# A change to a kernel

A Trainium2 kernel in raw Bass. Each change is traced through the code before it is run; then its result is given, and at the end why.

## The inputs

From the reference program:

~~~python
D_MODEL = 1024
BATCH = 1
SEQ = 1024
DEPTH = 1
D_MIX = D_MODEL
SB_HEAD_DIM = 64
D_SB = D_MIX // 2
SB_HEADS = D_SB // SB_HEAD_DIM
BLOCK_Q = 128
D_LRU = D_MIX // 4
LRU_BLOCKS = 4
LRU_BLOCK = D_LRU // LRU_BLOCKS
LRU_CONV_WIDTH = 4
LRU_C = 8.0
D_CONF = D_MIX // 4
CONF_CONV_WIDTH = 31
D_IN = 3 * D_SB + 2 * D_LRU + 2 * D_CONF
N_GROUPS = 4
EXPERTS_PER_GROUP = 8
N_EXPERTS = N_GROUPS * EXPERTS_PER_GROUP
TOP_K_FINE = 2
D_EXPERT = D_MODEL // 2
MOE_BLOCK = 256
EPS = 1e-6
DEPTH_2 = 2
GRID_W = 64
CTX_LEN = 256
DEEPNORM_ALPHA = (2 * DEPTH_2) ** 0.25
DEEPNORM_BETA = (8 * DEPTH_2) ** -0.25
LN_EPS = 1e-6
N_EVEN = (DEPTH_2 + 1) // 2
N_ODD = DEPTH_2 // 2
GLA_HEADS = 4
GLA_DK = 64
GLA_DV = 128
GLA_QK_W = GLA_HEADS * GLA_DK
GLA_V_W = GLA_HEADS * GLA_DV
GLA_GATE_RANK = 16
GLA_TAU = 16.0
GLA_CHUNK = 64
MLA_HEADS = 8
MLA_NOPE = 64
MLA_ROPE = 32
MLA_V = 64
MLA_Q_RANK = 256
MLA_KV_RANK = 128
MLA_V_W = MLA_HEADS * MLA_V
MLA_SCALE = (MLA_NOPE + MLA_ROPE) ** -0.5
def setup_inputs(seed=0):
    out = dict(first_inputs(seed))
    for name, value in second_inputs(seed + 1).items():
        if name != "x":
            out[name + "_2"] = value
    return out
def setup_inputs(seed=0):
    import zlib
    import numpy as np
    out = dict(_drawn_inputs(seed))
    spreads = {}
    factors = {'k_norm_g': 2.785,
     'lru_ba': 8.0,
     'lru_bx': 6.201,
     'conf_ln_b': 4.255,
     'conf_pw_b': 2.903,
     'ctx_2': 8.0,
     'c_ctx_2': 4.153,
     'ada_b_2': 5.148,
     'gla_b_2': 8.0,
     'gla_norm_g_2': 8.0,
     'mla_q_norm_g_2': 8.0,
     'mla_w_uq_2': 6.905,
     'mla_kv_norm_g_2': 8.0,
     'sgu_b_2': 4.841}
    for name, (base, spread) in spreads.items():
        noise = np.random.default_rng([zlib.crc32(name.encode()), seed]).standard_normal(out[name].shape)
        drawn = base * np.exp(spread * noise) if base else spread * noise
        out[name] = jnp.asarray(drawn.astype(out[name].dtype))
    for name, factor in factors.items():
        out[name] = (out[name] * factor).astype(out[name].dtype)
    return out
~~~

## The kernel

This version passes the check below. Parts that the changes do not touch are left out, as marked.

~~~python
from contextlib import ExitStack
import concourse.bass as bass
from concourse import mybir
F32 = mybir.dt.float32
F32R = mybir.dt.float32r
I32 = mybir.dt.int32
U32 = mybir.dt.uint32
ALU = mybir.AluOpType
ACT = mybir.ActivationFunctionType
AX = mybir.AxisListType.X
ADD, SUB, MUL, MAX, MIN = ALU.add, ALU.subtract, ALU.mult, ALU.max, ALU.min
EPS = 1e-6
# ... lines 13 to 16 left out
    def up(self, *key):
        self.n += self.step
        assert not Signal.settled or self.count[key] == self.n, (self.sem, key)
        self.count[key] = self.n
        return self.sem, self.step
    def at(self, *key):
        return self.sem, self.count[key] if Signal.settled else self.count.get(key, 0)
# ... lines 24 to 26 left out
    def up(self, *key):
        return self.base.up(self.stage, *key)
    def at(self, *key):
        return self.base.at(self.stage, *key)
# ... lines 31 to 42 left out
    def wait_ge(self, sem, value):
        if value > self.had.get(id(sem), 0):
            self.had[id(sem)] = value
            self.e.wait_ge(sem, value)
    def then(self, ins, sig, *key):
        ins.then_inc(*sig.up(*key))
        self.wait_ge(*sig.at(*key))
class Ring:
    def __init__(self, banks):
        self.banks, self.bank, self.before, self.empty = banks, {}, {}, {}
        self.start()
    def start(self):
        self.at, self.held = {}, {}
    def take(self, key, order):
        n = self.at.get(order, 0)
        self.at[order] = n + 1
        return self.take_bank(key, order[n % len(order)])
    def take_bank(self, key, b):
        self.bank[key] = b
        self.before[key] = self.held.get(b)
        self.held[b] = key
        return self.banks[b]
    def ps(self, *key):
        return self.banks[self.bank[key]]
# ... lines 67 to 74 left out
NT = 8
D = 1024
# ... lines 77 to 118 left out
def build(nc, A, out):
    constants_at = {}
    at = 0
# ... lines 122 to 126 left out
    NC = at
    ctx = ExitStack()
    with ctx:
        MEM = ctx.enter_context(nc.sbuf_tensor("mem", [128, 401 * K4 // 2], F32))
        mem_at = nc.sbuf_base - 401 * K4 * 2
        CS = ctx.enter_context(nc.sbuf_tensor("cst", [128, NC - 256], F32))
        SM = ctx.enter_context(nc.sbuf_tensor("small", [128, 534], F32))
        PSM = ctx.enter_context(nc.psum_tensor("psm", [128, 8, 512], F32))
        PB = Ring([PSM[:, i, :] for i in range(8)])
# ... lines 136 to 140 left out
        def load(name):
            return sig(name, 16)
        def mem(kb, shape, p=128):
            n = 1
            for s in shape:
                n *= s
            o = round(kb * K4)
            ap = MEM[0:p, o:o + n]
            if len(shape) == 2:
                ap = ap.rearrange("p (a b) -> p a b", a=shape[0])
            if len(shape) == 3:
                ap = ap.rearrange("p (a b c) -> p a b c", a=shape[0], b=shape[1])
            return ap
# ... lines 154 to 159 left out
        def cst(name):
            o, n = constants_at[name]
            return CS[:, o:o + n]
# ... lines 163 to 168 left out
        def mm(p, o, l, r, start, stop):
            return p.e.matmul(o, l, r, start=start, stop=stop, skip_group_check=True)
# ... lines 171 to 174 left out
        ALL = (0, 1, 2, 3, 4, 5, 6, 7)
        def take(p, *key, order=ALL):
            ps = PB.take(key, order)
            for count in PB.emptied(*key):
                p.wait_ge(*count)
            return ps
# ... lines 181 to 190 left out
        epsc = small(1)
        LN_EXP = "natural_log_exp_and_others"
        def rsqrt(p, o, src, n, s, *key):
            p.then(p.e.activation(o, src, ACT.Ln, scale=1.0 / n, bias=epsc[0:o.shape[0], 0:1]), s, "ln", *key)
            return p.e.activation(o, o, ACT.Exp, scale=-0.5)
        X = mem(0, [NT, D])
        W0, W1, W2 = 64, 80, 96
        TB = 184.5
        xs = A["x"][0].rearrange("(t p) d -> p t d", p=128)
        class Pieces:
# ... lines 201 to 224 left out
            def fetch(self, p, i, *first):
                kb, srcs, R, n = self.pieces[i]
                for count in first:
                    p.wait_ge(*count)
                if self.prior[i] in self.free:
                    p.wait_ge(*self.free[self.prior[i]])
                for j, (src, o, m) in enumerate(srcs):
                    p.e.dma_start(mem(kb + 8, [R, n])[:, :, o:o + m], src).then_inc(*self.loads[kb].up(self.name, i, j))
            def frees(self, i, count):
                self.free[i] = count
            def landed(self, i):
                kb, srcs, _, _ = self.pieces[i]
                return self.loads[kb].at(self.name, i, len(srcs) - 1)
            def split_scalar(self, p, i):
                kb, _, R, n = self.pieces[i]
                w = R // 2 * n
                p.wait_ge(*self.landed(i))
                for q in range(2):
                    h, _ = self.halves(kb, w, q)
                    p.e.activation(h, mem(kb + 8, [R * n])[:, w * q:w * q + w], ACT.Copy).then_inc(*self.hi_done.up(i, q))
            def split_vector(self, p, i):
                kb, _, R, n = self.pieces[i]
                w = R // 2 * n
                p.wait_ge(*self.landed(i))
                for q in range(2):
                    h, l = self.halves(kb, w, q)
                    p.wait_ge(*self.hi_done.at(i, q))
                    p.e.tensor_tensor(l, mem(kb + 8, [R * n])[:, w * q:w * q + w], h.bitcast(F32), SUB
                                      ).then_inc(*self.lo_done.up(i, q))
        slot_in = {kb: load(f"slot{kb}_in") for kb in (64, 72, 80, 88, 96, 104, 112, 128, 144, 147, 160)}
        def piece(kb, src, col, n=256):
            return kb, [(src[:, :, col:col + n], 0, n)], 8, n
        def wide(k0, k1, src, col):
# ... lines 258 to 265 stand in the diff
        bnb = small(24)
        mv = small(16)
        mvv = mv.rearrange("p (t k) -> p t k", k=2)
        rs8 = small(8)
        nb8 = small(8)
        sq8 = small(8)
        def bn_row(p, s, i, src, *key):
# ... lines 273 to 275 left out
            p.e.bn_aggr(mvv[:, i, :], b).then_inc(*s.up("mv", i, *key))
        class Turned:
            def __init__(self, name, n, get, center, dst, scale, shift, at=range(112, 144, 4)):
                self.n, self.get, self.center, self.dst, self.scale, self.shift, self.name = n, get, center, dst, scale, shift, name
                self.tmp = [mem(at[i], [D]) for i in range(n)]
                self.pe, self.act, self.dve = sig(name + "_turned"), sig(name + "_act"), sig(name + "_dve")
            def all_there(self):
# ... lines 283 to 343 stand in the diff
                    if self.shift is None:
                        o = p.e.activation(h, src, ACT.Copy, scale=self.scale[:, c:c + 1])
                    else:
                        if c % 2:
                            p.wait_ge(*self.dve.at("mod", q, c))
                        else:
                            p.then(p.e.activation(src, src, ACT.Identity, scale=self.scale[:, c:c + 1], bias=self.shift[:, c:c + 1]),
                                   self.act, "mod", q, c)
                        o = p.e.activation(h, src, ACT.Copy)
                    o.then_inc(*self.act.up("hi", q, c))
            def mod_vector(self, p, q, c, m):
# ... lines 355 to 363 stand in the diff
                        self.mod_vector(p, q, c, m)
                    p.wait_ge(*self.act.at("hi", q, c))
                    if self.shift is None:
                        o = p.e.scalar_tensor_tensor(l, src, self.scale[:, c:c + 1], h.bitcast(F32), MUL, SUB)
                    else:
# ... lines 369 to 375 stand in the diff
        rows = mem(150, [256])
        ct = small(94)
        ctv = ct.rearrange("p (j r) -> p j r", j=2)
        XRP = mem(160, [2, 1027])
        XG = mem(168.25, [2, 1024])
        UP = mem(176.25, [2, 1054])
        gw = mem(TB + 12, [4, 128])
        CSQ = [small(1), small(1)]
        CDB, CLG, CLB, CPB, LCW, LCB, LBA, LBX, LAM, ONG = 31, 32, 33, 34, 35, 39, 40, 41, 42, 43
# ... lines 385 to 395 stand in the diff
            p.e.dma_start(rows[0:31, :], A["conf_dw_w"][0]).then_inc(*columns_in.up("dw"))
            for r, nm in enumerate(("conf_dw_b", "conf_ln_g", "conf_ln_b", "conf_pw_b")):
                p.e.dma_start(rows[31 + r:32 + r, :], A[nm]).then_inc(*columns_in.up(nm))
            p.e.dma_start(rows[35:39, :], A["lru_conv_w"][0]).then_inc(*columns_in.up("cw"))
            for r, nm in enumerate(("lru_conv_b", "lru_ba", "lru_bx", "lru_lambda")):
                p.e.dma_start(rows[39 + r:40 + r, :], A[nm]).then_inc(*columns_in.up(nm))
            p.e.dma_start(rows[43:47, :], A["out_norm_g"][0].rearrange("(m n) -> m n", m=4)).then_inc(*columns_in.up("all"))
            p.e.memset(XRP[:, :, 0:3], 0.0).then_inc(*pro_pool.up("xr"))
            p.e.memset(UP[:, :, 0:30], 0.0).then_inc(*pro_pool.up("up"))
            p.then(p.e.memset(gw, 0.0), pro_pool, "gw")
            for gi, nm in enumerate(("lru_wa", "lru_wx")):
# ... lines 407 to 443 stand in the diff
        YC = mem(176.25, [2, 1024])
        w_in = A["w_in"][0].rearrange("(p c) n -> p c n", c=8)
        conf_w = [(kb, [(w_in[:, :, 2048 + 128 * j:2176 + 128 * j], 0, 128),
                        (w_in[:, :, 2304 + 128 * j:2432 + 128 * j], 128, 128)], 8, 256) for j, kb in ((0, W0), (1, W1))]
        WI = Pieces("w_in", conf_w + [piece(W0, w_in, 1536), piece(W1, w_in, 1792)] +
                    [piece((W0, W1)[q % 2], w_in, 256 * q) for q in range(4)] + wide(W2, W0, w_in, 1024), slot_in)
        in_pe, in_act, in_dve = sig("in_pe"), sig("in_act"), sig("in_dve")
# ... lines 451 to 518 stand in the diff
                        p.wait_ge(*in_pe.at("p1", j, half))
# ... lines 520 to 547 stand in the diff
                p.wait_ge(*in_pe.at("qs", 15))
# ... lines 549 to 555 stand in the diff
                p.wait_ge(*in_dve.at("qk", k - 2))
            rsqrt(p, rb[k % 2], PB.ps("qs", k), 64, in_act, "r", k).then_inc(*in_act.up("r", k))
            PB.frees(("qs", k), in_act.at("ln", "r", k))
        def project_vector(p, lru, conf):
# ... lines 560 to 574 stand in the diff
                        p.wait_ge(*in_pe.at("p1", j, half))
# ... lines 576 to 604 stand in the diff
            p.wait_ge(*in_dve.at("gk"))
            p.e.scalar_tensor_tensor(QK[:, e, 512 * half:512 * half + 512], PB.ps("qk", k), CSQ[e // 4][:, 0:1], rb[k % 2],
                                     MUL, MUL).then_inc(*in_dve.up("qk", k))
            PB.frees(("qk", k), in_dve.at("qk", k))
        la8, la8n, lt1, lt2 = small(2), small(2), small(2), small(2)
        LX = [mem(W2, [1024]), mem(W2 + 4, [1024])]
        LA, LI, LTM = mem(W2 + 8, [1024]), mem(W2 + 12, [1024]), mem(TB + 14, [512])
        def lru_tensor(p):
            yield
            yield
            for j in range(2):
# ... lines 616 to 626 stand in the diff
            p.then(p.e.activation(lt1, ctv[:, :, LAM], ACT.Abs), lru_act, "abs")
            p.then(p.e.activation(lt1, lt1, ACT.Exp, scale=-1.0), lru_act, "exp")
            p.e.activation(lt1, lt1, ACT.Ln, bias=1.0).then_inc(*lru_act.up("sp"))
            yield
            yield
            for j in range(2):
                LT = XRP[:, j, 0:1024]
                for half in range(2):
                    for g, (dst, b) in enumerate(((LA, LBA), (LI, LBX))):
                        p.wait_ge(*lru_pe.at("g", j, half, g))
                        if j:
                            p.wait_ge(*lru_dve.at("y", 0))
# ... lines 639 to 659 stand in the diff
            p.wait_ge(*lru_act.at("sp"))
            p.then(p.e.tensor_tensor(lt1, lt1, lt2, ADD), lru_dve, "sp")
            p.e.tensor_scalar(la8n, lt1, 8.0, None, MUL).then_inc(*lru_dve.up("lan"))
            p.e.tensor_scalar(la8, lt1, -8.0, None, MUL).then_inc(*lru_dve.up("la"))
            p.wait_ge(*pro_pool.at("xr"))
            for j in range(2):
                p.wait_ge(*in_dve.at("xr", 1, 1))
                p.then(p.e.tensor_scalar(LX[j], XRP[:, j, 3:1027], tap(j, LCW + 3), tap(j, LCB), MUL, ADD), lru_dve, "c3", j)
                for i in range(3):
                    o = p.e.scalar_tensor_tensor(LX[j], XRP[:, j, i:i + 1024], tap(j, LCW + i), LX[j], MUL, ADD)
                    if i < 2:
                        p.then(o, lru_dve, "c", j, i)
                o.then_inc(*lru_dve.up("x", j))
# ... lines 673 to 685 stand in the diff
                p.then(p.e.tensor_tensor(LT, LT, LI, MUL), lru_dve, "ui", j)
                p.then(p.e.tensor_tensor(LT, LT, LX[j], MUL), lru_dve, "u", j)
                yield
                p.wait_ge(*lru_act.at("a", j))
# ... lines 690 to 696 stand in the diff
        def conf_tensor(p):
            for _ in range(62):
                yield
            for half in range(2):
# ... lines 701 to 709 left out
                p.wait_ge(*conf_act.at("sq", half, 1))
# ... lines 711 to 724 left out
        def conf_scalar(p):
            for _ in range(62):
                yield
            for half in range(2):
# ... lines 729 to 731 left out
                for j in range(2):
# ... lines 733 to 735 left out
                    p.e.activation(CQ[:, j, :], CA[:, j, s0], ACT.Square).then_inc(*conf_act.up("sq", half, j))
# ... lines 737 to 739 left out
                rsqrt(p, CR, PB.ps("cs", half), 256, conf_act, "r", half).then_inc(*conf_act.up("r", half))
# ... lines 741 to 748 left out
                for j in range(2):
                    yield
                    p.wait_ge(*conf_pe.at("pw", half, j))
                    p.e.activation(YC[:, j, s0], PB.ps("cw", half, j), ACT.Identity, bias=tap(j, CPB)
                                   ).then_inc(*conf_act.up("y", half, j))
                    PB.frees(("cw", half, j), conf_act.at("y", half, j))
# ... lines 755 to 763 stand in the diff
                    d = p.e.scalar_tensor_tensor(CA[:, j, :], UP[:, j, i:i + 1024], tap(j, i), CA[:, j, :], MUL, ADD)
# ... lines 765 to 814 left out
        def attention_sync(p):
# ... lines 816 to 819 left out
            for i in range(NT):
                if i == 6:
                    p.wait_ge(*wo_dve.at(5))
                p.e.dma_start(X[:, i, :], xs[:, i, :]).then_inc(*x_in[i].up("again"))
        def steps_tensor(p):
            p.wait_ge(*at_act.at("step"))
            for i in range(NT + 1):
                if i < NT:
                    ps = take_bank(p, i % 4, "dv", i)
                    p.wait_ge(*in_dve.at("v", i))
# ... lines 830 to 851 left out
        def keys_tensor(p, s):
            hp, qt = ITEMS[s]
            n = 128 * qt + 128
            for c in range(1 + qt // 4):
                k, w = CHUNK.index((s, c)), min(512, n - 512 * c)
                if s == 0:
                    p.wait_ge(*in_dve.at("qk", 15))
# ... lines 859 to 893 left out
        def turn_left_copy(p, s):
            hp, qt = ITEMS[s]
            G = s // 2
            for b in range(1 + qt // 2):
# ... lines 898 to 901 left out
                elif G == 0:
                    p.wait_ge(*in_pe.at("v", 7))
# ... lines 904 to 1147 left out
        LT = mem(60, [512])
# ... lines 1149 to 1158 left out
            p.then(p.e.tensor_tensor(sq8, mvv[:, :, 0], mvv[:, :, 0], MUL), n2_dve, "sq")
            p.e.tensor_tensor(sq8, sq8, mvv[:, :, 1], ADD).then_inc(*n2_dve.up("ms"))
# ... lines 1161 to 1246 left out
            p.then(p.e.tensor_tensor(o, o, iota, ADD), rt_dve, "at", *key)
# ... lines 1248 to 1282 left out
            p.then(e.tensor_tensor(G1, s2, wg_, MUL), rt_dve, "g1")
# ... lines 1284 to 1303 left out
            p.then(e.tensor_scalar(OV, PO, float(CAP), None, ALU.is_ge), rt_dve, "over")
# ... lines 1305 to 1435 left out
        def turn_tensor(p, n):
            k = n % 2
            p.wait_ge(*rows_in[k].at(n))
            for q in range(2):
                ps = take_bank(p, q, "x", n, q)
                for c in range(4):
                    last = p.e.transpose(ps[:, 128 * c:128 * c + 128], XGB[k][:, 4 * q + c::8], cst("ident"))
                last.then_inc(*moe_pe.up("x", n, q))
# ... lines 1444 to 1705 left out
        for key in ("l0", "c0", "l1"):
# ... lines 1707 to 1715 left out
        HC = two_rows(64, 192, 256)
        HL = two_rows(32, 0, T)
# ... lines 1718 to 1743 left out
                p.e.tensor_scalar(SCL[key], SCL[key], 1.0, None, ADD).then_inc(*ev_dve.up("scale", key))
# ... lines 1745 to 1774 left out
        for n_, key in enumerate(plain):
# ... lines 1776 to 1817 left out
        def by_tokens_tensor(p, name, i, w, row):
            src, nrm, t0 = (HC, nC, 128 * row) if row < 2 else (HL, nL, 128 * (row - 2))
# ... lines 1820 to 1905 left out
        for src, gain, nj, chunks in ((CKV.unsqueeze(1), kvc, 1, ((0, 256), (256, 512), (768, 512))), (CQL, qnc, 2, ((0, 512), (512, 512)))):
# ... lines 1907 to 1991 left out
        def decays_scalar(p, u):
            tau, k = u // 2, u % 2
            GB, QM, KM, QE, KD, E1, E2, DC = SETS[k]
            bias = gbc[:, 2 * k + tau:2 * k + tau + 1]
# ... lines 1996 to 2019 left out
        def decays_vector(p, u):
            tau, k = u // 2, u % 2
            GB, QM, KM, QE, KD, E1, E2, DC = SETS[k]
            bias = gbc[:, 2 * k + tau:2 * k + tau + 1]
# ... lines 2024 to 2061 left out
        def gla_tensor(p):
            run(decays_tensor(p, 0), 100)
            for u, tau, k in UNITS:
# ... lines 2065 to 2080 left out
                order = state_order(k)
# ... lines 2082 to 2151 left out
        def gla_vector(p):
# ... lines 2153 to 2159 left out
            for u, tau, k in UNITS:
                DC = SETS[k][7]
                ahead = decays_vector(p, u + 1) if u < 3 else iter(())
                order = state_order(k)
# ... lines 2164 to 2166 left out
                p.e.tensor_copy(SS[:, order[0], :], PB.ps("s0", u)[:, 0:128]).then_inc(*gl_dve.up("s", u, 0))
# ... lines 2168 to 2291 left out
                p.e.activation(MV[:, i, :], PB.ps("mv", i), ACT.Copy).then_inc(*up_act.up("mv", i))
# ... lines 2293 to 2330 left out
                p.e.tensor_copy(MV[:, i, :], PB.ps("mv", i)).then_inc(*up_dve.up("mv", i))
# ... lines 2332 to 2469 left out
        class Post:
# ... lines 2471 to 2487 left out
            def split_scalar(self, p):
                self.before(p)
                y, w = self.parts
                for j in range(8):
                    p.e.activation(y.hi[j], self.tile(j), ACT.Copy).then_inc(*self.act.up("y", j))
                for j in range(8):
                    p.wait_ge(*self.w_in[j // 4].at())
                    p.e.activation(w.hi[j], self.W[:, j, :], ACT.Copy).then_inc(*self.act.up("w", j))
            def split_vector(self, p):
                self.before(p)
                y, w = self.parts
                for j in range(8):
                    p.wait_ge(*self.act.at("y", j))
                    p.e.tensor_tensor(y.lo[j], self.tile(j), y.hi[j].bitcast(F32), SUB).then_inc(*self.dve.up("y", j))
                for j in range(8):
                    p.wait_ge(*self.w_in[j // 4].at())
                    p.wait_ge(*self.act.at("w", j))
                    p.e.tensor_tensor(w.lo[j], self.W[:, j, :], w.hi[j].bitcast(F32), SUB).then_inc(*self.dve.up("w", j))
# ... lines 2506 to 2548 left out
                    p.e.scalar_tensor_tensor(nb8[:, i:i + 1], mvv[:, i, 0:1], -1.0, rs8[:, i:i + 1], MUL, MUL).then_inc(*self.dve.up("nb", i))
# ... lines 2550 to 2660 left out
        def odd_scalar(p):
# ... lines 2662 to 2697 left out
            for i in range(4):
                for part in range(2):
                    p.wait_ge(*od_pe.at("ab", i, part))
                    p.e.activation(AB.hi[2 * i + part], PB.ps("ab", i, part), ACT.Copy).then_inc(*od_act.up("ab", i, part))
                if i == 1:
                    WD.split_scalar(p, 11)
        def odd_vector(p):
# ... lines 2705 to 2714 left out
            for i in range(8):
                p.wait_ge(*od_act.at("v", i))
                for g_ in range(4):
                    n_ = 4 * i + g_
                    p.then(p.e.bn_stats(VST[:, n_, :], VT[:, i, 128 * g_:128 * g_ + 128]), od_dve, "bn", n_)
                    p.e.bn_aggr(VMV[:, n_, :], VST[:, n_, :]).then_inc(*od_dve.up("mv", n_))
                if i == 5:
                    WD.split_vector(p, 2)
            for n, (name, j0) in enumerate(CHANNELS):
# ... lines 2724 to 2730 left out
                for j, half in JH:
                    k = 2 * (j0 + j) + half
                    if name == "f" and half:
# ... lines 2734 to 2740 left out
                        p.e.tensor_tensor(FO[:, j0 + j, 1:512], FA[j], back, SUB).then_inc(*od_dve.up("f", j0 + j))
# ... lines 2742 to 2767 left out
            for i in range(4):
                for part in range(2):
                    p.wait_ge(*od_act.at("ab", i, part))
                    p.e.tensor_tensor(AB.lo[2 * i + part], PB.ps("ab", i, part), AB.hi[2 * i + part].bitcast(F32), SUB
                                      ).then_inc(*od_dve.up("ab", i, part))
# ... lines 2773 to 2782 left out
        def out_of_dft(p, g_):
# ... lines 2784 to 2788 left out
            p.e.tensor_tensor(MINUS[g_], PLUS[g_], PB.ps("dft", g_, 1), SUB).then_inc(*od_dve.up("minus", g_))
# ... lines 2790 to 2801 left out
        def out_sync(p):
            for i in range(NT):
                p.wait_ge(*post1.pool.at("x", i))
                p.e.dma_start(od[:, i, :], X[:, i, :]).then_inc(*out_done.up(i))
# ... lines 2806 to 2813 left out
        def sync(e):
# ... lines 2815 to 2826 left out
            post1.sync(p)
# ... lines 2828 to 2835 stand in the diff
            w_out_tensor(p)
# ... lines 2837 to 2850 left out
        def scalar(e):
            p = On(e)
            norm1_scalar(p)
            conf = conf_scalar(p)
# ... lines 2855 to 2867 left out
            post0.split_scalar(p)
            post0.scalar(p)
            odd_scalar(p)
            p.e.preload_act_table_set(LN_EXP)
# ... lines 2872 to 2878 stand in the diff
            attention_vector(p, conf)
# ... lines 2880 to 2935 left out
~~~

## The check

Each version is built for the chip and then run in the instruction-level simulator with its race detector on. The run must end, and the outputs must be finite and agree with the reference within bounds. A version can fail by a data race, a semaphore race, a deadlock, NaN or inf, wrong values, a read of memory that it has not written, or a refusal by the build. The simulator fills memory that was never written with NaN and refuses most reads of bytes that still belong to an earlier tile.

## Change 1, to the kernel above

~~~diff
--- before.py
+++ after.py
@@ -258,8 +258,8 @@
             return [(kb, [(src[:, 4 * q:4 * q + 4, col:col + 512], 0, 512)], 4, 512) for q, kb in enumerate((k0, k1))]
         def joined(a, b):
             return Two(a.hi + b.hi, a.lo + b.lo)
-        def proj3(p, key, w, col, src, t0, m=128, n=512):
-            ps = take(p, *key)
+        def proj3(p, key, w, col, src, t0, m=128, n=512, order=ALL):
+            ps = take(p, *key, order=order)
             for c in range(8):
                 last = mm3(p, ps[0:m, 0:n], w, src, c, slice(col, col + m), slice(t0, t0 + n), c == 0, c == 7)
             return last
@@ -283,61 +283,65 @@
                 return self.dve.at("lo", (self.n + 3) // 4 - 1, 7)
             def half_there(self, q):
                 return self.dve.at("lo", q, 7)
-            def stats_vector(self, p, arrived):
-                n = self.n
-                for i in range(n):
+            def part(self, q):
+                return range(self.n) if q is None else range(4 * q, min(4 * q + 4, self.n))
+            def stats_vector(self, p, arrived, q=None):
+                for i in self.part(q):
                     for count in arrived(i):
                         p.wait_ge(*count)
                     bn_row(p, self.dve, i, self.get(i))
-                p.wait_ge(*self.dve.at("mv", n - 1))
+                self.mean_square_vector(p, q)
+            def mean_square_vector(self, p, q=None):
+                a, b = self.part(q)[0], self.part(q)[-1] + 1
+                p.wait_ge(*self.dve.at("mv", b - 1))
                 if not self.center:
-                    p.then(p.e.tensor_tensor(sq8[:, 0:n], mvv[:, 0:n, 0], mvv[:, 0:n, 0], MUL), self.dve, "sq")
-                    p.e.tensor_tensor(sq8[:, 0:n], sq8[:, 0:n], mvv[:, 0:n, 1], ADD).then_inc(*self.dve.up("ms"))
-            def stats_scalar(self, p):
-                n = self.n
+                    p.then(p.e.tensor_tensor(sq8[:, a:b], mvv[:, a:b, 0], mvv[:, a:b, 0], MUL), self.dve, "sq", q)
+                    p.e.tensor_tensor(sq8[:, a:b], sq8[:, a:b], mvv[:, a:b, 1], ADD).then_inc(*self.dve.up("ms", q))
+            def stats_scalar(self, p, q=None):
+                a, b = self.part(q)[0], self.part(q)[-1] + 1
                 if not self.center:
-                    p.wait_ge(*self.dve.at("ms"))
-                    src = sq8[:, 0:n]
+                    p.wait_ge(*self.dve.at("ms", q))
+                    src = sq8[:, a:b]
                 else:
-                    p.wait_ge(*self.dve.at("mv", n - 1))
-                    src = mvv[:, 0:n, 1]
-                rsqrt(p, rs8[:, 0:n], src, 1, self.act, "rs").then_inc(*self.act.up("rs"))
-            def center_vector(self, p):
-                n = self.n
-                p.wait_ge(*self.act.at("rs"))
-                p.e.scalar_tensor_tensor(nb8[:, 0:n], mvv[:, 0:n, 0], -1.0, rs8[:, 0:n], MUL, MUL).then_inc(*self.dve.up("nb"))
-            def norm_vector(self, p):
+                    p.wait_ge(*self.dve.at("mv", b - 1))
+                    src = mvv[:, a:b, 1]
+                rsqrt(p, rs8[:, a:b], src, 1, self.act, "rs", q).then_inc(*self.act.up("rs", q))
+            def center_vector(self, p, q=None):
+                a, b = self.part(q)[0], self.part(q)[-1] + 1
+                p.wait_ge(*self.act.at("rs", q))
+                p.e.scalar_tensor_tensor(nb8[:, a:b], mvv[:, a:b, 0], -1.0, rs8[:, a:b], MUL, MUL).then_inc(*self.dve.up("nb", q))
+            def norm_vector(self, p, q=None):
                 if self.center:
-                    p.wait_ge(*self.dve.at("nb"))
-                p.wait_ge(*self.act.at("rs"))
-                for i in range(1, self.n, 2):
+                    p.wait_ge(*self.dve.at("nb", q))
+                p.wait_ge(*self.act.at("rs", q))
+                for i in self.part(q)[1::2]:
                     if self.center:
                         o = p.e.tensor_scalar(self.tmp[i], self.get(i), rs8[:, i:i + 1], nb8[:, i:i + 1], MUL, ADD)
                     else:
                         o = p.e.tensor_scalar(self.tmp[i], self.get(i), rs8[:, i:i + 1], None, MUL)
                     o.then_inc(*self.dve.up("norm", i))
-            def norm_scalar(self, p):
+            def norm_scalar(self, p, q=None):
                 if self.center:
-                    p.wait_ge(*self.dve.at("nb"))
-                p.wait_ge(*self.act.at("rs"))
-                for i in range(0, self.n, 2):
+                    p.wait_ge(*self.dve.at("nb", q))
+                p.wait_ge(*self.act.at("rs", q))
+                for i in self.part(q)[0::2]:
                     if self.center:
                         o = p.e.activation(self.tmp[i], self.get(i), ACT.Identity, scale=rs8[:, i:i + 1], bias=nb8[:, i:i + 1])
                     else:
                         o = p.e.activation(self.tmp[i], self.get(i), ACT.Copy, scale=rs8[:, i:i + 1])
                     o.then_inc(*self.act.up("norm", i))
-            def blocks(self):
-                return [(q, c, min(4, self.n - 4 * q)) for q in range((self.n + 3) // 4) for c in range(8)]
-            def turn_tensor(self, p):
-                for q, c, m in self.blocks():
+            def blocks(self, half=None):
+                return [(q, c, min(4, self.n - 4 * q)) for q in range((self.n + 3) // 4) for c in range(8) if half in (None, q)]
+            def turn_tensor(self, p, half=None):
+                for q, c, m in self.blocks(half):
                     ps = take(p, self.name, q, c)
                     for j in range(m):
                         i = 4 * q + j
                         p.wait_ge(*(self.dve if i % 2 else self.act).at("norm", i))
                         last = p.e.transpose(ps[:, 128 * j:128 * j + 128], self.tmp[i][:, c::8], cst("ident"))
                     last.then_inc(*self.pe.up(q, c))
-            def split_scalar(self, p):
-                for q, c, m in self.blocks():
+            def split_scalar(self, p, half=None):
+                for q, c, m in self.blocks(half):
                     s_ = slice(512 * q, 512 * q + 128 * m)
                     src, h = PB.ps(self.name, q, c)[:, 0:128 * m], self.dst.hi[c][:, s_]
                     p.wait_ge(*self.pe.at(q, c))
@@ -355,9 +359,9 @@
                 src = PB.ps(self.name, q, c)[:, 0:128 * m]
                 p.wait_ge(*self.pe.at(q, c))
                 p.e.tensor_scalar(src, src, self.scale[:, c:c + 1], self.shift[:, c:c + 1], MUL, ADD).then_inc(*self.dve.up("mod", q, c))
-            def split_vector(self, p):
-                p.wait_ge(*self.dve.at("norm", self.n // 2 * 2 - 1))
-                for q, c, m in self.blocks():
+            def split_vector(self, p, half=None):
+                p.wait_ge(*self.dve.at("norm", self.part(half)[-1] // 2 * 2 + 1 if self.n > 1 else 0))
+                for q, c, m in self.blocks(half):
                     s_ = slice(512 * q, 512 * q + 128 * m)
                     src, h, l = PB.ps(self.name, q, c)[:, 0:128 * m], self.dst.hi[c][:, s_], self.dst.lo[c][:, s_]
                     if self.shift is not None and c % 2:
@@ -369,7 +373,7 @@
                         o = p.e.tensor_tensor(l, src, h.bitcast(F32), SUB)
                     o.then_inc(*self.dve.up("lo", q, c))
                     PB.frees((self.name, q, c), self.dve.at("lo", q, c))
-        consts_in, columns_in, gates_in = load("consts_in"), load("columns_in"), load("gates_in")
+        consts_in, columns_in, gates_in, g1_in = load("consts_in"), load("columns_in"), load("gates_in"), load("g1_in")
         x_in = [load(f"x{i}_in") for i in range(NT)]
         pro_pe, pro_act, pro_dve, pro_pool = sig("pro_pe"), sig("pro_act"), sig("pro_dve"), sig("pro_pool")
         g1, gq, gk = small(8), small(1), small(1)
@@ -385,11 +389,13 @@
         def tap(j, r):
             return ctv[:, j, r:r + 1]
         def prologue_sync(p):
-            p.e.dma_start(CS[:, :], A["k_small"][:, 0:NC - 256]).then_inc(*consts_in.up())
             for i in range(NT):
-                p.e.dma_start(X[:, i, :], xs[:, i, :]).then_inc(*x_in[i].up("x"))
+                p.e.dma_start(XIN[i], xs[:, i, :]).then_inc(*x_in[i].up("x"))
+                if i == 3:
+                    p.e.dma_start(CS[:, :], A["k_small"][:, 0:NC - 256]).then_inc(*consts_in.up())
+                    WI.fetch(p, 0)
         def prologue_pool(p):
-            p.e.dma_start(g1, A["norm1_g"][0].rearrange("(p c) -> p c", c=8)).then_inc(*columns_in.up("g1"))
+            p.e.dma_start(g1, A["norm1_g"][0].rearrange("(p c) -> p c", c=8)).then_inc(*g1_in.up())
             for g, nm in ((gq, "q_norm_g"), (gk, "k_norm_g")):
                 for h in range(2):
                     p.e.dma_start(g[64 * h:64 * h + 64, :], A[nm][0].rearrange("(p c) -> p c", c=1)).then_inc(*columns_in.up(nm, h))
@@ -407,37 +413,46 @@
                 for n in range(4):
                     q = 64 * (n % 2)
                     p.e.dma_start(gw[q:q + 64, 2 * gi + n // 2, q:q + 64], A[nm][0][n]).then_inc(*gates_in.up(gi, n))
-        def prologue_tensor(p):
-            p.wait_ge(*consts_in.at())
+        def rows_tensor(p):
             p.wait_ge(*columns_in.at("all"))
             ps = take(p, "rows")
             for j in range(2):
                 last = p.e.transpose(ps[:, 47 * j:47 * j + 47], rows[0:47, 128 * j:128 * j + 128], cst("ident")[0:47, 0:47])
             last.then_inc(*pro_pe.up("rows"))
-        def prologue_vector(p):
-            p.e.memset(epsc, EPS).then_inc(*pro_dve.up("eps"))
+        def rows_vector(p):
             p.wait_ge(*pro_pe.at("rows"))
             p.e.tensor_copy(ct, PB.ps("rows")[:, 0:94]).then_inc(*pro_dve.up("ct"))
             PB.frees(("rows",), pro_dve.at("ct"))
         HT2 = two_rows(32, 0, T)
-        n1 = Turned("norm1", NT, lambda i: X[:, i, :], False, HT2, g1, None)
+        XIN = [mem(112 + 4 * i, [D]) for i in range(NT)]
+        n1 = Turned("norm1", NT, lambda i: XIN[i], False, HT2, g1, None)
         def norm1_scalar(p):
             p.e.preload_act_table_set(LN_EXP)
             p.wait_ge(*pro_dve.at("eps"))
-            p.wait_ge(*columns_in.at("all"))
-            n1.stats_scalar(p)
-            n1.norm_scalar(p)
-            n1.split_scalar(p)
+            n1.stats_scalar(p, 0)
+            n1.norm_scalar(p, 0)
+            WI.split_scalar(p, 0)
+            p.wait_ge(*g1_in.at())
+            n1.split_scalar(p, 0)
+            WI.split_scalar(p, 1)
+            n1.stats_scalar(p, 1)
+            n1.norm_scalar(p, 1)
         def norm1_vector(p):
-            n1.stats_vector(p, lambda i: [x_in[i].at("x")])
-            n1.norm_vector(p)
-            p.wait_ge(*columns_in.at("all"))
-            n1.split_vector(p)
+            p.e.memset(epsc, EPS).then_inc(*pro_dve.up("eps"))
+            n1.stats_vector(p, lambda i: [x_in[i].at("x")], 0)
+            n1.norm_vector(p, 0)
+            WI.split_vector(p, 0)
+            p.wait_ge(*g1_in.at())
+            n1.split_vector(p, 0)
+            n1.stats_vector(p, lambda i: [x_in[i].at("x")], 1)
+            WI.split_vector(p, 1)
+            n1.norm_vector(p, 1)
+            rows_vector(p)
         QK = mem(112, [8, T])
         VH = [rounded(TB + 2 * i, 512) for i in range(NT)]
         VL = [rounded(80 + 2 * i, 512) for i in range(NT)]
         sigb = [mem(TB, [512]), mem(TB + 2, [512])]
-        sqb = [mem(TB + 4, [512]), mem(TB + 6, [512])]
+        sqb = [mem(TB + 4, [512]), mem(TB + 6, [512]), *sigb]
         rb = [mem(TB + 8, [512]), mem(TB + 10, [512])]
         XR0 = mem(160, [1024])
         YB = XG
@@ -451,68 +466,76 @@
         lru_pe, lru_act, lru_dve = sig("lru_pe"), sig("lru_act"), sig("lru_dve")
         conf_pe, conf_act, conf_dve, pw_in = sig("conf_pe"), sig("conf_act"), sig("conf_dve"), load("pw_in")
         QKT = [(e, half) for e in range(8) for half in range(2)]
-        CU = [(j, half) for j in range(2) for half in range(2)]
+        CU = [(j, half) for half in range(2) for j in range(2)]
+        QB, SB_, GB_, VB = (0, 1, 2, 3, 4), (5,), (6,), (0, 1, 2, 3, 4, 5, 6)
         def run(steps, n=1):
             for _ in range(n):
                 next(steps, None)
         def project_sync(p):
-            for i in range(8):
+            for i in range(1, 8):
                 WI.fetch(p, i)
             WI.fetch(p, 8, lru_dve.at("y", 1), lru_pe.at("g", 1, 1, 1))
             WI.fetch(p, 9)
         def project_tensor(p, lru, conf):
-            for j, half in CU:
+            n1.turn_tensor(p, 0)
+            for k, (j, half) in enumerate(CU):
+                if k == 1:
+                    n1.turn_tensor(p, 1)
+                    rows_tensor(p)
                 p.wait_ge(*WI.lo_done.at(j, 1))
                 p.wait_ge(*n1.half_there(half))
                 proj3(p, ("cg", j, half), WI.two[j], 128, HT2, 512 * half).then_inc(*in_pe.up("cg", j, half))
                 proj3(p, ("cv", j, half), WI.two[j], 0, HT2, 512 * half).then_inc(*in_pe.up("cv", j, half))
                 WI.frees(j, in_pe.at("cv", j, half))
+                run(conf, 6 * (k == 3))
             for j in range(4):
                 p.wait_ge(*WI.lo_done.at(2 + j // 2, 1))
                 for half in range(2):
                     proj3(p, ("p1", j, half), WI.two[2 + j // 2], 128 * (j % 2), HT2, 512 * half).then_inc(*in_pe.up("p1", j, half))
-                    run(conf, 2)
+                    run(conf, 4 if j < 2 else 2)
+                    run(lru, j == 3)
                 if j % 2:
                     WI.frees(2 + j // 2, in_pe.at("p1", j, 1))
             for k, (e, half) in enumerate(QKT):
                 p.wait_ge(*WI.lo_done.at(4 + e // 2, 1))
-                proj3(p, ("qk", k), WI.two[4 + e // 2], 128 * (e % 2), HT2, 512 * half).then_inc(*in_pe.up("qk", k))
-                if k:
-                    qk_tail_tensor(p, k - 1)
-                for n in (2, 1):
-                    run(conf, n)
+                proj3(p, ("qk", k), WI.two[4 + e // 2], 128 * (e % 2), HT2, 512 * half, order=QB).then_inc(*in_pe.up("qk", k))
+                if k >= 2:
+                    qk_tail_tensor(p, k - 2)
+                for _ in range(2):
+                    run(conf)
                     run(lru)
                 if e % 2 and half:
-                    if e == 3:
-                        run(lru, 100)
                     WI.frees(4 + e // 2, in_pe.at("qk", k))
-            qk_tail_tensor(p, 15)
-            run(lru, 100)
+            for k in (14, 15):
+                qk_tail_tensor(p, k)
             w = joined(WI.two[8], WI.two[9])
             for q in range(2):
                 p.wait_ge(*WI.lo_done.at(8 + q, 1))
             for i in range(NT):
-                ps = take(p, "v", i)
+                ps = take(p, "v", i, order=VB)
                 for c in range(8):
                     last = mm3(p, ps[:, :], HT2, w, c, slice(128 * i, 128 * i + 128), slice(0, 512), c == 0, c == 7)
                 last.then_inc(*in_pe.up("v", i))
-                run(conf, 6)
+                run(conf, 4)
             WI.frees(8, in_pe.at("v", 7))
             WI.frees(9, in_pe.at("v", 7))
         def qk_tail_tensor(p, k):
-            ps = take(p, "qs", k)
+            ps = take(p, "qs", k, order=SB_)
             p.wait_ge(*in_act.at("sq", k))
-            mm(p, ps[:, :], cst("bd64"), sqb[k % 2], True, True).then_inc(*in_pe.up("qs", k))
+            mm(p, ps[:, :], cst("bd64"), sqb[k % 4], True, True).then_inc(*in_pe.up("qs", k))
+        SPLIT_AT = {1: 5, 5: 6, 9: 7, 14: 9, 15: 8}
         def project_scalar(p, lru, conf):
-            WI.split_scalar(p, 0)
             for k, (j, half) in enumerate(CU):
+                if k == 1:
+                    n1.split_scalar(p, 1)
                 p.wait_ge(*in_pe.at("cg", j, half))
                 if k >= 2:
                     p.wait_ge(*in_dve.at("up", k - 2))
                 p.e.activation(sigb[k % 2], PB.ps("cg", j, half), ACT.Sigmoid).then_inc(*in_act.up("sg", k))
                 PB.frees(("cg", j, half), in_act.at("sg", k))
-                if half == 0:
-                    WI.split_scalar(p, 1 + j)
+                if k >= 2:
+                    WI.split_scalar(p, k)
+                run(conf, 6 * (k == 3))
             for j in range(4):
                 for half in range(2):
                     if j >= 2:
@@ -520,28 +543,25 @@
                         p.e.activation(XG[:, j - 2, 512 * half:512 * half + 512], PB.ps("p1", j, half), ACT.Gelu_apprx_tanh
                                        ).then_inc(*in_act.up("xg", j - 2, half))
                         PB.frees(("p1", j, half), in_act.at("xg", j - 2, half))
-                    run(conf, 2)
-                if j % 2 == 0:
-                    WI.split_scalar(p, 3 + j // 2)
+                    run(conf, 4 if j < 2 else 2)
+                    run(lru, j == 3)
+                if j == 2:
+                    WI.split_scalar(p, 4)
             p.e.preload_act_table_set(LN_EXP)
             for k, (e, half) in enumerate(QKT):
                 p.wait_ge(*in_pe.at("qk", k))
+                if k >= 4:
+                    p.wait_ge(*in_pe.at("qs", k - 4))
+                p.e.activation(sqb[k % 4], PB.ps("qk", k), ACT.Square).then_inc(*in_act.up("sq", k))
                 if k >= 2:
-                    p.wait_ge(*in_pe.at("qs", k - 2))
-                p.e.activation(sqb[k % 2], PB.ps("qk", k), ACT.Square).then_inc(*in_act.up("sq", k))
-                if k:
-                    qk_tail_scalar(p, k - 1)
-                for n in (2, 1):
-                    run(conf, n)
+                    qk_tail_scalar(p, k - 2)
+                for _ in range(2):
+                    run(conf)
                     run(lru)
-                if half:
-                    if e % 2 == 0:
-                        WI.split_scalar(p, 5 + e // 2)
-                    elif e == 3:
-                        run(lru, 100)
-            qk_tail_scalar(p, 15)
-            run(lru, 100)
-            WI.split_scalar(p, 9)
+                if k in SPLIT_AT:
+                    WI.split_scalar(p, SPLIT_AT[k])
+            for k in (14, 15):
+                qk_tail_scalar(p, k)
             for i in range(NT):
                 p.wait_ge(*in_pe.at("v", i))
                 p.wait_ge(*in_dve.at("qk", 15))
@@ -549,7 +569,7 @@
                 p.wait_ge(*lru_dve.at("y", 1))
                 p.wait_ge(*lru_pe.at("g", 1, 1, 1))
                 p.e.activation(VH[i], PB.ps("v", i), ACT.Copy).then_inc(*in_act.up("v", i))
-                run(conf, 6)
+                run(conf, 4)
         def qk_tail_scalar(p, k):
             p.wait_ge(*in_pe.at("qs", k))
             if k >= 2:
@@ -560,15 +580,17 @@
             p.wait_ge(*columns_in.at("all"))
             p.e.tensor_scalar(CSQ[0], gq, 0.125, None, MUL).then_inc(*in_dve.up("gq"))
             p.e.tensor_scalar(CSQ[1], gk, 1.0, None, MUL).then_inc(*in_dve.up("gk"))
-            WI.split_vector(p, 0)
             for k, (j, half) in enumerate(CU):
+                if k == 1:
+                    n1.split_vector(p, 1)
                 p.wait_ge(*in_pe.at("cv", j, half))
                 p.wait_ge(*in_act.at("sg", k))
                 p.e.tensor_tensor(UP[:, j, 30 + 512 * half:542 + 512 * half], PB.ps("cv", j, half), sigb[k % 2], MUL
                                   ).then_inc(*in_dve.up("up", k))
                 PB.frees(("cv", j, half), in_dve.at("up", k))
-                if half == 0:
-                    WI.split_vector(p, 1 + j)
+                if k >= 2:
+                    WI.split_vector(p, k)
+                run(conf, 6 * (k == 3))
             for j in range(4):
                 for half in range(2):
                     if j < 2:
@@ -576,29 +598,26 @@
                         p.e.tensor_copy(XRP[:, j, 3 + 512 * half:515 + 512 * half], PB.ps("p1", j, half)
                                         ).then_inc(*in_dve.up("xr", j, half))
                         PB.frees(("p1", j, half), in_dve.at("xr", j, half))
-                    run(conf, 2)
-                if j % 2 == 0:
-                    WI.split_vector(p, 3 + j // 2)
+                    run(conf, 4 if j < 2 else 2)
+                    run(lru, j == 3)
+                if j == 2:
+                    WI.split_vector(p, 4)
             for k, (e, half) in enumerate(QKT):
-                if k:
-                    qk_tail_vector(p, k - 1)
-                for n in (2, 1):
-                    run(conf, n)
+                if k >= 2:
+                    qk_tail_vector(p, k - 2)
+                for _ in range(2):
+                    run(conf)
                     run(lru)
-                if half:
-                    if e % 2 == 0:
-                        WI.split_vector(p, 5 + e // 2)
-                    elif e == 3:
-                        run(lru, 100)
-            qk_tail_vector(p, 15)
-            run(lru, 100)
-            WI.split_vector(p, 9)
+                if k in SPLIT_AT:
+                    WI.split_vector(p, SPLIT_AT[k])
+            for k in (14, 15):
+                qk_tail_vector(p, k)
             for i in range(NT):
                 p.wait_ge(*in_act.at("v", i))
                 p.wait_ge(*in_pe.at("qk", 15))
                 p.e.tensor_tensor(VL[i], PB.ps("v", i), VH[i].bitcast(F32), SUB).then_inc(*in_dve.up("v", i))
                 PB.frees(("v", i), in_dve.at("v", i))
-                run(conf, 6)
+                run(conf, 4)
         def qk_tail_vector(p, k):
             e, half = QKT[k]
             p.wait_ge(*in_act.at("r", k))
@@ -616,11 +635,12 @@
                 p.wait_ge(*gates_in.at(1, 3))
                 for half in range(2):
                     for g in range(2):
-                        ps = take(p, "lg", j, half, g)
+                        ps = take(p, "lg", j, half, g, order=GB_)
                         p.wait_ge(*lru_dve.at("x", j))
                         mm(p, ps[:, :], gw[:, 2 * g + j, :], LX[j][:, 512 * half:512 * half + 512], True, True
                            ).then_inc(*lru_pe.up("g", j, half, g))
-                for _ in range(6):
+                        yield
+                for _ in range(8):
                     yield
         def lru_scalar(p):
             p.wait_ge(*pro_dve.at("ct"))
@@ -639,21 +659,26 @@
                         p.e.activation(dst[:, 512 * half:512 * half + 512], PB.ps("lg", j, half, g), ACT.Sigmoid, bias=tap(j, b)
                                        ).then_inc(*lru_act.up("g", j, half, g))
                         PB.frees(("lg", j, half, g), lru_act.at("g", j, half, g))
+                        yield
                 p.wait_ge(*lru_act.at("g", j, 1, 1))
                 p.wait_ge(*lru_dve.at("la"))
                 p.wait_ge(*lru_dve.at("x", 1))
                 p.then(p.e.activation(LT, LA, ACT.Tanh, scale=la8n[:, j:j + 1]), lru_act, "tanh", j)
+                p.e.preload_act_table_set(LN_EXP)
                 p.e.activation(LA, LA, ACT.Exp, scale=la8[:, j:j + 1]).then_inc(*lru_act.up("a", j))
-                p.e.preload_act_table_set(LN_EXP)
-                yield
-                yield
+                yield
+                for half in range(2):
+                    t = LT[:, 512 * half:512 * half + 512]
+                    if half or j:
+                        p.wait_ge(*lru_dve.at("one", *((j, 0) if half else (0, 1))))
+                    p.then(p.e.activation(LTM, t, ACT.Ln, bias=1.0), lru_act, "1+t", j, half)
+                    p.e.activation(t, t, ACT.Ln, scale=2.0).then_inc(*lru_act.up("2t", j, half))
+                    yield
                 yield
                 p.wait_ge(*lru_dve.at("one", j, 1))
-                p.e.activation(LT, LT, ACT.Sqrt).then_inc(*lru_act.up("root", j))
-                p.e.preload_act_table_set(LN_EXP)
-                yield
-                yield
-                yield
+                p.e.activation(LT, LT, ACT.Exp, scale=0.5).then_inc(*lru_act.up("root", j))
+                for _ in range(4):
+                    yield
         def lru_vector(p):
             p.wait_ge(*pro_dve.at("ct"))
             p.then(p.e.tensor_scalar(lt2, ctv[:, :, LAM], -1.0, 0.0, MUL, MAX), lru_dve, "neg")
@@ -673,13 +698,12 @@
                 yield
             for j in range(2):
                 LT = XRP[:, j, 0:1024]
-                yield
+                for _ in range(5):
+                    yield
                 for half in range(2):
                     s0 = slice(512 * half, 512 * half + 512)
-                    p.wait_ge(*lru_act.at("tanh", j))
-                    p.then(p.e.tensor_scalar(LTM, LT[:, s0], 1.0, None, ADD), lru_dve, "plus", j, half)
-                    p.then(p.e.reciprocal(LTM, LTM), lru_dve, "over", j, half)
-                    p.e.scalar_tensor_tensor(LT[:, s0], LT[:, s0], 2.0, LTM, MUL, MUL).then_inc(*lru_dve.up("one", j, half))
+                    p.wait_ge(*lru_act.at("2t", j, half))
+                    p.e.tensor_tensor(LT[:, s0], LT[:, s0], LTM, SUB).then_inc(*lru_dve.up("one", j, half))
                     yield
                 yield
                 p.wait_ge(*lru_act.at("root", j))
@@ -690,7 +714,8 @@
                 p.then(p.e.tensor_tensor_scan(LI, LA, LT, 0.0, MUL, ADD), lru_dve, "h", j)
                 p.wait_ge(*in_act.at("xg", 1, 1))
                 p.e.tensor_tensor(YB[:, j, :], LI, XG[:, j, :], MUL).then_inc(*lru_dve.up("y", j))
-                yield
+                for _ in range(3):
+                    yield
         CA, CQ, CR = mem(144, [2, 1024]), mem(152, [2, 512]), mem(156, [512])
         pw = mem(158, [2, 256])
         AZ = (7,)
@@ -755,9 +780,9 @@
                     yield
         def conf_vector(p):
             p.wait_ge(*pro_pool.at("up"))
-            p.wait_ge(*in_dve.at("up", 3))
             p.wait_ge(*n1.pe.at(1, 7))
             for j in range(2):
+                p.wait_ge(*in_dve.at("up", 2 + j))
                 p.then(p.e.tensor_scalar(CA[:, j, :], UP[:, j, 30:1054], tap(j, 30), tap(j, CDB), MUL, ADD), conf_dve, "c", j, 30)
                 for i in range(30):
                     yield
@@ -2828,8 +2853,7 @@
             out_sync(p)
         def tensor(e):
             p = On(e)
-            prologue_tensor(p)
-            n1.turn_tensor(p)
+            p.wait_ge(*consts_in.at())
             conf = conf_tensor(p)
             project_tensor(p, lru_tensor(p), conf)
             attention_tensor(p, conf)
@@ -2872,7 +2896,6 @@
             post1.scalar(p)
         def vector(e):
             p = On(e)
-            prologue_vector(p)
             norm1_vector(p)
             conf = conf_vector(p)
             project_vector(p, lru_vector(p), conf)
~~~

### Trace

1. The hunks in order.
- `proj3`: gains `order=ALL`, passed on to `take`.
- `Turned`: methods gain `q`/`half`; keys "sq", "ms", "rs", "nb" gain `q`; slices become `a:b` of `sq8`, `mvv`, `rs8`, `nb8`.
- New load signal `g1_in`.
- `prologue_sync`: x goes to `XIN[i]` (kb 112+4i); the constants and `WI.fetch(p, 0)` go out after tile 3.
- `prologue_tensor`/`prologue_vector` become `rows_tensor`/`rows_vector`; the `epsc` memset moves into `norm1_vector`.
- `norm1_*`: two halves, with WI splits 0 and 1 between; `rows_vector` is called last in `norm1_vector`.
- `sqb`: four entries, two of them from `sigb`.
- `project_*`: `CU` reordered; bank orders `QB`, `SB_`, `GB_`, `VB`; second-half turning at k == 1; new split schedule; tails two behind.
- `lru_*`: reciprocal and Sqrt become Ln/Ln/SUB/Exp; more yields.
- `conf_vector`: waits "up" 2+j per j.
- `tensor`/`vector`: the prologue calls are removed, a `consts_in` wait remains.

2. `proj3` with the default order. `take(p, *key, order=ALL)` calls `PB.take`, which does `n = self.at.get(order, 0)` and hands out `order[n % len(order)]`. The count is per order tuple. The cg and cv calls pass no order, so they share the ALL sequence with `turn_tensor` and `rows`.

3. `Turned` ranges, n = 8. `part(0)` is 0..3, `part(1)` is 4..7. For q=1, a=4 and b=8: `mean_square_vector` waits "mv" 7, then squares columns 4:8. `norm_vector` takes `[1::2]` = 5, 7 and `norm_scalar` takes 4, 6. In `split_vector`, half 0 gives `3 // 2 * 2 + 1` = 3 and half 1 gives 7, both of them produced on the vector engine. `blocks(1)` yields q=1, c=0..7. The indices agree.

4. In-place norm: is `XIN[i]` also `tmp[i]`? Both are `mem(112 + 4 * i, [D])`, so yes. The statistics must finish before the overwrite. Scalar normalises after `self.act.at("rs", q)`, whose source waits on `self.dve.at("ms", q)`, which follows "mv" b-1 on the vector engine. Vector waits on the same "rs". The bn reads of a half therefore end before either engine writes that half. Elementwise input and output coincide exactly, with no shifted overlap.

5. Moved reads: `epsc` is now written first in `norm1_vector`, and scalar waits `pro_dve.at("eps")` before its first rsqrt. `g1` arrives by DMA under `g1_in`, and scalar and vector both wait `g1_in.at()` before the split that uses the scale. `cst("ident")` is covered by the tensor queue's `p.wait_ge(*consts_in.at())`. These close.

6. Piece 0 is now fetched in `prologue_sync`, and `project_sync` starts at 1, so each piece is fetched once. Splits 0 and 1 are in `norm1_*`; k=2 and 3 give pieces 2 and 3; j == 2 gives 4; `SPLIT_AT` gives 5, 6, 7, 9, 8. All ten appear, in the same order on scalar and vector.

7. Now the bank walk on the tensor queue. After the `consts_in` wait, `conf_tensor(p)` and `lru_tensor(p)` are only generators, so the first take is in `n1.turn_tensor(p, 0)`.
- Blocks (0,0)..(0,7): n = 0..7, banks 0..7.
- k=0: `("cg",0,0)` n=8, bank 0; `("cv",0,0)` n=9, bank 1.
- k=1: `n1.turn_tensor(p, 1)`: (1,0)..(1,5) take n = 10..15, banks 2..7; (1,6) takes n=16, bank 0, held before by cg(0,0); (1,7) takes n=17, bank 1, held before by cv(0,0).
- `rows_tensor(p)` then takes n=18, bank 2, held before by (1,0).

8. What must happen before (1,7) may be issued? `take` does `for count in PB.emptied(*key): p.wait_ge(*count)`. The body of `emptied` is left out, but `before[key]` records cv(0,0), and the release recorded for that key is `PB.frees(("cv", j, half), in_dve.at("up", k))`, with k=0. So the tensor queue waits at (1,7) for `in_dve` "up" 0. Bank 0 needs "sg" 0 from scalar, which follows `norm1_scalar`; nothing there waits on rows, so that one can be met.

9. Where does vector issue "up" 0? The queue runs `norm1_vector(p)` whole, then `project_vector`. The tail of `norm1_vector` is
`n1.norm_vector(p, 1)`
`rows_vector(p)`
and `rows_vector` begins with `p.wait_ge(*pro_pe.at("rows"))`. Only after that does `project_vector` increment "gq" and "gk" and, at k=0, "up" 0.

10. Where does tensor issue "rows"? At k == 1: `n1.turn_tensor(p, 1)` and then `rows_tensor(p)`, whose last transpose carries `pro_pe.up("rows")`. The transpose of (1,7) stands ahead of it on the same queue, and the wait in front of (1,7) needs "up" 0. The circle: tensor at (1,7) waits for vector "up" 0; vector at `rows_vector` waits for "rows"; "rows" sits behind (1,7).

11. Could the wait be already satisfied or skipped? `wait_ge` skips only when `value` was had before. The printed increments of `in_dve` start with gq=1, gk=2, up 0=3, all after `rows_vector`. Tensor's earlier waits are on `consts_in`, the norm signals, `WI.lo_done` and the norm1 "lo" counts; none is on `in_dve`. Another engine cannot supply the count, since "up" is issued in `project_vector` alone.

12. Does a second (1,6)-type release matter too? (1,0) in bank 2 would also have to be emptied for `rows`: its "lo" comes from `n1.split_vector(p, 1)` at vector k == 1, again after `rows_vector`. So even without the cv bank, the rows take at n=18 waits for a vector instruction behind the rows wait. The cycle is doubled.

13. Do the engines reach this point on every run? Tensor needs `consts_in`, norm 0..7, WI piece 0, "lo" (0,7) and "sg" 0, all given before block (1,7). Scalar finishes `norm1_scalar`, does Sigmoid k=0, and goes into `n1.split_scalar(p, 1)`. Vector finishes the norm of half 1 and stops at rows. The stop is certain and independent of timing.

14. The remaining places, briefly. `sqb` entries 2 and 3 alias `sigb`, last read by vector "up" 2 and 3; scalar's `WI.split_scalar(p, 2)` and `(p, 3)` and the later "xg" work come before k=2 of QKT, and the qk matmuls stand behind the cv and p1 work. The Ln form computes ln(2t) − ln(1+t), half of it exponentiated, equal to the old square root of 2t/(1+t). None of this is reached.

15. Weighing: the cycle of steps 8 to 10 rests on printed queue orders and bank counts, and comes before any of the later changes. No data access ahead of it was found unordered. The forecast is a hang with tensor at block (1,7) and vector at the rows wait.

Verdict before the run: it deadlocks (chance of passing: 4 in 100).

### Result

The version deadlocked.

~~~text
DeadlockException: Deadlock detected!
simulate(): machine quiescent with 18 timeline(s) still parked — deadlock:
  Core 0: DVE waits for PE, PE waits for DVE.
  The program has branches, so an instruction said to be still to come may never run.
  Core 0: DVE is stuck at I-15314 (TensorCopy, kernel.py:424): pro_pe (Sem123) is 0 and must be >= 1. PE I-296 (Matmult, kernel.py:420) would add 1, but comes 6 instructions af
~~~

## Trying a fix

Steps 8 to 10 found this cycle: DVE's TensorCopy I-15314 in `rows_vector` waits for `pro_pe` 1, which PE's I-296 would add behind block (1,7), itself waiting for "up" 0; the message is cut at "af". A repair must issue "rows" ahead of the second half's transposes.

~~~diff
--- before.py
+++ after.py
@@ -481,6 +481,6 @@
             for k, (j, half) in enumerate(CU):
                 if k == 1:
+                    rows_tensor(p)
                     n1.turn_tensor(p, 1)
-                    rows_tensor(p)
                 p.wait_ge(*WI.lo_done.at(j, 1))
                 p.wait_ge(*n1.half_there(half))
~~~

"rows" now takes n=10, bank 2, held before by (0,2), whose "lo" the vector engine gives before `rows_vector`. The second half takes n=11 to 18: (1,5) needs "sg" 0, (1,6) needs "up" 0, (1,7) needs "ct"; none now waits behind itself. Later counts from n=19 are unchanged. The risk left is a fault in the rescheduled convolution, `lru` or attention parts that the hang hid; the printed step counts agree, so passing is likely. Chance of passing: 82 in 100.

The patched version passed the check.

The run confirms that taking "rows" before the second half cures the hang; the patched version was not run on a chip. "A repair must issue "rows" ahead of the second half's transposes" is too strong: calling `rows_vector(p)` in `project_vector` after `n1.split_vector(p, 1)` also opens the circle. The patch gives up turning the second half ahead of the `columns_in` "all" wait.

## Why change 1 failed

The rule is in the code: each queue runs in order, and a bank is retaken only after its last holder's release. Before the change `prologue_tensor` issued "rows" as the tensor queue's first take, and `prologue_vector` copied it before norm1, so no held bank stood between them. A chip would hang too; the Trainium skill's hang page lists unsatisfiable semaphore waits as a cause.

The trace in hindsight. Steps 7 to 10 decided it, and the recount agrees with them. Step 11's list of the tensor queue's earlier waits leaves out the `in_act` "sg" 0 wait at block (1,6), which step 8 names, but its conclusion that none is on `in_dve` holds. Step 12's second blocker also holds by the code; in the patched version rows is take 10 on bank 2, held before by (0,2), whose "lo" comes before the rows wait. Step 8 rested on the left-out body of `emptied`, inferred from `before[key]` and `PB.frees`; the deadlock agrees with that reading. Step 14's two places, `sqb` sharing `sigb` and the Ln form, are not reached in the failing run; the patched version keeps both, and the check found no fault in them there.

To carry over. When a wait, or the instruction that satisfies it, is moved within its queue, list every wait that the producing queue must pass first, the bank releases among them; none of these may need, directly or through another queue, an instruction that stands behind the first wait.
